# A change to a kernel

A Trainium2 kernel in raw Bass. Each change is traced through the code before it is run; then its result is given, and at the end why.

## The inputs

From the reference program:

~~~python
D_MODEL = 1024
BATCH = 1
SEQ = 256
DEPTH = 4
N_MIXERS = 3
N_A = (DEPTH + 2) // 3
N_B = (DEPTH + 1) // 3
N_C = DEPTH // 3
EPS = 1e-6
GM_CHUNK = 128
GM_GROUPS = 8
GM_INNER = 2 * D_MODEL
GM_GROUP_DIM = GM_INNER // GM_GROUPS
MLA_HEADS = 8
MLA_Q_RANK = D_MODEL // 4
MLA_KV_RANK = D_MODEL // 8
MLA_NOPE = 128
MLA_ROPE = 64
MLA_V = 128
ROPE_THETA = 10000.0
ATTN_BLOCK = 128
HG_HEADS = 8
HG_DK = 128
HG_DV = D_MODEL // HG_HEADS
HG_CHUNK = 64
FF_DIM = 2816
CONV_W = 3
DEPTH_2 = 2
D_MIX = D_MODEL
GROUP_DIM = 64
W_A = D_MIX // 4
W_SSD = D_MIX // 2
W_CONF = D_MIX - W_A - W_SSD
A_CONV = 3
SSD_HEAD_DIM = 64
SSD_HEADS = W_SSD // SSD_HEAD_DIM
SSD_GROUPS = 2
SSD_STATE = 128
SSD_CONV = 4
SSD_CHUNK = 128
SSD_XBC = W_SSD + 2 * SSD_GROUPS * SSD_STATE
CONF_KERNEL = 31
IN_COLS = 3 * W_A + W_SSD + SSD_XBC + SSD_HEADS + 2 * W_CONF
D_FF = ((8 * D_MODEL // 3 + 127) // 128) * 128
N_EXPERTS = 8
TOP_K = 2
D_FF_EXPERT = 7 * D_MODEL // 2
MOE_BLOCK = 128
EPS_2 = 1e-5
def setup_inputs(seed=0):
    out = dict(first_inputs(seed))
    for name, value in second_inputs(seed + 1).items():
        if name != "x":
            out[name + "_2"] = value
    return out
def setup_inputs(seed=0):
    import zlib
    import numpy as np
    out = dict(_drawn_inputs(seed))
    spreads = {}
    factors = {'conf_ln_g_2': 3.507,
     'conf_ln_b_2': 4.223,
     'norm_final_2': 8.125,
     'mla_q_norm_g': 3.006,
     'ssd_norm_w_2': 3.172,
     'norm_ffn_2': 2.934}
    for name, (base, spread) in spreads.items():
        noise = np.random.default_rng([zlib.crc32(name.encode()), seed]).standard_normal(out[name].shape)
        drawn = base * np.exp(spread * noise) if base else spread * noise
        out[name] = __import__('jax').numpy.asarray(drawn.astype(out[name].dtype))
    for name, factor in factors.items():
        out[name] = (out[name] * factor).astype(out[name].dtype)
    return out
~~~

## The kernel

This version passes the check below. Parts that the changes do not touch are left out, as marked.

~~~python
from contextlib import ExitStack
import concourse.bass as bass
from concourse import mybir
import numpy as np
F32 = mybir.dt.float32
I32 = mybir.dt.int32
ALU = mybir.AluOpType
ACT = mybir.ActivationFunctionType
AX_X = mybir.AxisListType.X
P = 128
TOK = 256
D = 1024
KD = D // P
DEPTH, DEPTH_2 = 4, 2
EPS, EPS_2 = 1e-6, 1e-5
FF = 2816
KF = FF // P
GM_INNER, GM_GROUPS = 2048, 8
KG = GM_INNER // P
HEADS = 8
Q_RANK, KV_RANK, NOPE, ROPE = 256, 128, 128, 64
# ... lines 22 to 34 left out
UP_CHUNKS = [(4, 512, 2), (4, 512, 2), (4, 512, 2), (2, 256, 1)]
UP_SLOTS, DOWN_SLOTS = 14, 7
SLOTS = UP_SLOTS + DOWN_SLOTS
SLOT = 4096
LEVELS = [128, 64, 32, 16, 8, 4, 2, 1]
NEG = -1e30
RING = 4
# ... lines 42 to 48 stand in the diff
    "hg_in": (16, 16), "hg_o": (4, 16), "ff_up": (KF, 16), "ff_down": (16, KF // 2),
    "hy_in": (12, 16), "hy_out": (4, 16), "sw_up": (KF, 16), "sw_down": (16, KF // 2),
}
# ... lines 52 to 84 left out
COL, NCOL = column_layout()
CONST = {"mask": 0, "ident": 8 * P, "tri": 9 * P, "neg": 10 * P, "ones": 11 * P, "sel": 13 * P,
         "iota": 21 * P, "prior": 22 * P, "expert": 22 * P + 8, "base": 22 * P + 16, "nth": 22 * P + 26}
NCONST = 22 * P + 36
class Count:
    def __init__(self, sem):
        self.sem = sem
        self.seen = {}
        self.made = 0
    def tick(self):
        self.made += 1
        return self.sem
    def own(self, eng):
        eng.wait_ge(self.sem, self.made)
    def wait(self, eng, n=1):
        self.seen[eng] = self.seen.get(eng, 0) + n
        eng.wait_ge(self.sem, self.seen[eng])
    def now(self, eng):
        return self.seen.get(eng, 0)
    def skip(self, eng, n):
        self.seen[eng] = self.seen.get(eng, 0) + n
def build(nc, ins, out, stages=STAGES):
    order = program_order(stages)
    first_slab, n = {}, 0
    for sec in order:
        first_slab[sec] = n
        n += SLABS[sec[0]][0]
    with ExitStack() as ctx:
        def sb(name, shape, dt=F32):
            return ctx.enter_context(nc.sbuf_tensor(name, shape, dt))
        def sem(name):
            return ctx.enter_context(nc.semaphore(name))
        ring = sb("ring", [P, RING, SLAB_TILES * P])
        X = sb("X", [P, KD, TOK])
        H = sb("H", [P, KD, TOK])
        T = sb("T", [P, KD, TOK])
        C = sb("C", [P, 4, 2, TOK])
        A = sb("A", [P, 32, TOK])
        B = sb("B", [P, 64, TOK])
        R = sb("R", [P, 2, TOK])
        MU = sb("MU", [P, TOK])
        posi = sb("posi", [P, TOK], I32)
        rt = sb("rt", [P, 6, 2, EXPERTS])
        vec = sb("vec", [P, NCOL])
# ... lines 129 to 135 stand in the diff
        wsbs = sb("wsbs", [P, 2 * GM_GROUPS * P])
        small = sb("small", [P, 64])
        lbs = sb("lbs", [P, 6, KD])
        passes = sb("passes", [P, 7, ENTRIES + 1])
        plan_i = sb("plan_i", [P, ENTRIES + 1], I32)
        ps = [ctx.enter_context(nc.psum_tensor(f"ps{i}", [P, 512], F32)) for i in range(8)]
# ... lines 142 to 144 left out
        ones = con[:, CONST["ones"]:CONST["ones"] + P]
        ones_wide = con[:, CONST["ones"]:CONST["ones"] + TOK]
        def V(name, i=0, n=1):
            return vec[:, COL[name] + i:COL[name] + i + n]
        def sel(h):
            return con[:, CONST["sel"] + h * P:CONST["sel"] + (h + 1) * P]
        w_ready = [sem(f"w_ready{b}") for b in range(RING)]
        vec_ready = sem("vec_ready")
        con_ready = sem("con_ready")
        in_ready = sem("in_ready")
        c_ready = sem("c_ready")
# ... lines 156 to 162 stand in the diff
        pe_done = Count(sem("pe_done"))
        free_act = sem("free_act")
        free_dve = sem("free_dve")
        act_step = Count(sem("act_step"))
        dve_step = Count(sem("dve_step"))
        act_done = Count(sem("act_done"))
        act_pe = Count(sem("act_pe"))
        dve_act = Count(sem("dve_act"))
        dve_pe = Count(sem("dve_pe"))
        h_ready = Count(sem("h_ready"))
        silu_done = Count(sem("silu_done"))
        g_ready = Count(sem("g_ready"))
# ... lines 175 to 183 left out
        side_copied = sem("side_copied")
        side_added = sem("side_added")
        put_done = sem("put_done")
# ... lines 187 to 192 stand in the diff
        def norm_of(kind, i):
            if kind == "final_1":
                return 0, None, X, COL["final_g"], None, None
            if kind == "final_2":
                return 1, None, H, COL["norm_final_2"], None, None
# ... lines 198 to 200 left out
            return 0, m, H, COL["ffn_g" if kind == "ffn" else "mix_g"] + i * KD, m + KD, m + 2 * KD
        def run(do):
            for kind, i in stages:
                if kind != "ada":
# ... lines 205 to 210 stand in the diff
        h_tok = B[:, 8:16, :].rearrange("p (t a) c -> p t (a c)", t=2)
        gathered = [B[:, 16:20, :].rearrange("p a (r c) -> p (a r) c", c=P),
# ... lines 213 to 249 left out
        before, total = {}, dict(freed)
        for sec in order:
# ... lines 252 to 259 stand in the diff
        def _(sp):
            sp.dma_start(vec[:, :], ins["vectors"]).then_inc(vec_ready, 16)
            sp.dma_start(cact[:, :], ins["c_rows"]).then_inc(c_ready, 16)
            sp.dma_start(X[:, :, :], ins["x"]).then_inc(in_ready, 16)
            sp.dma_start(con[:, :], ins["constants"]).then_inc(con_ready, 16)
            for n in range(ADA_FIRST // 2):
                sp.dma_start(B[:, 8 * n:8 * n + 8, :].rearrange("p (q a) t -> p q (a t)", q=2),
                             ins["w_ada"][2 * n:2 * n + 2].rearrange("q p k -> p q k")).then_inc(ada_first[n], 16)
            for name, use in order:
                n, tiles = SLABS[name]
                g0 = first_slab[(name, use)]
                src = ins["w_" + name]
# ... lines 272 to 294 left out
            def expert(r, e):
                for n in range(SLOTS):
# ... lines 297 to 302 left out
                    src = ins["w_moe_up"][e * UP_SLOTS + n] if n < UP_SLOTS else \
                        ins["w_moe_down"][e * DOWN_SLOTS + (n - UP_SLOTS)]
                    sp.dma_start(slot_of[b], src).then_inc(moe_ready[b], 16)
            sp.wait_ge(slab_done, slabs_before_moe)
# ... lines 307 to 313 left out
            h_ready.wait(sp, h_total)
            sp.dma_start(out, H[:, :, :]).then_inc(out_done, 16)
# ... lines 316 to 326 stand in the diff
            def slab_wait(g, r=0):
                pe.wait_ge(w_ready[g % RING], r * 16 + 16 * (g // RING + 1))
            def banks_back(sec):
                pe.wait_ge(free_act, before[sec]["act"])
                pe.wait_ge(free_dve, before[sec]["dve"])
            def bank_wait(sec, m, r=0):
                _, who = bank_uses(sec[0])
                pe.wait_ge({"act": free_act, "dve": free_dve}[who], r + (before[sec][who] + m - 3))
# ... lines 335 to 348 left out
            def gemm(sec, src, n=TOK, slabs=None):
                g0 = first_slab[sec]
                count = slabs or SLABS[sec[0]][0]
                banks_back(sec)
                s = 0
                if src is H:
                    slab_wait(g0)
                    bank_wait(sec, 0)
                    pair_as_made(ps[0], g0 % RING).then_inc(slab_done, 1)
                    for t in range(1, min(4, count)):
                        slab_wait(g0 + t)
                        bank_wait(sec, t)
                        pair(ps[t], (g0 + t) % RING, src, n).then_inc(slab_done, 1)
                    s = min(4, count)
                rounds = (count - s) // 4
                if rounds > 1:
                    with pe.Fori(0, rounds) as i:
                        for b in range(4):
                            slab_wait(g0 + s + b, i)
                            bank_wait(sec, s + b, i * 4)
                            pair(ps[b], (g0 + s + b) % RING, src, n).then_inc(slab_done, 1)
                    s += rounds * 4
                for t in range(s, count):
                    slab_wait(g0 + t)
                    bank_wait(sec, t)
                    pair(ps[t % 4], (g0 + t) % RING, src, n).then_inc(slab_done, 1)
# ... lines 375 to 462 left out
            def mla(i):
# ... lines 464 to 492 left out
                for b in range(4):
                    bank_wait(sec, 4 + b)
                    t, half = b // 2, b % 2
# ... lines 496 to 509 left out
                for h in range(HEADS):
# ... lines 511 to 521 left out
                    mm(ps[4 + h % 2][:, 0:TOK], v[:, 0, h * P:(h + 1) * P], pt[:, 0:256], start=True, stop=False)
                    mm(ps[4 + h % 2][:, P:TOK], v[:, 1, h * P:(h + 1) * P], pt[:, 256:384], start=False, stop=True)\
                        .then_inc(pe_done.sem, 1)
# ... lines 525 to 576 stand in the diff
                for n in range(4):
                    last = nc.tensor.transpose(ps[4][:, n * P:(n + 1) * P],
                                               B[:, 20 + n // 2, (n % 2) * P:(n % 2 + 1) * P], ident)
# ... lines 580 to 586 left out
                pe.wait_ge(free_act, before[("hy_out", i)]["act"])
                for g in range(SSD_GROUPS):
                    dst = ps[2 + g]
# ... lines 590 to 618 left out
            def moe(_):
# ... lines 620 to 651 left out
                def gather(hg_units, bank, half):
                    for k in range(4 * half, 4 * half + 4):
                        for t in range(2):
                            last = mm(ps[bank][:, (k % 4) * P:(k % 4) * P + hg_units * UNIT],
                                      h_tok[:, t, k * P:(k + 1) * P], place[:, t, 0:hg_units * UNIT],
                                      start=(t == 0), stop=(t == 1))
                    last.then_inc(side_done, 1)
# ... lines 659 to 689 left out
                def expert(r, hg, at, loop):
                    nu = units(r)
                    n = 0
                    for c, (slots, width, blocks) in enumerate(UP_CHUNKS):
                        per = KD // slots
                        for j in range(slots):
                            slot_ready(r, n)
                            slot = slot_of[n % 4]
# ... lines 698 to 720 left out
                    for q in range(DOWN_SLOTS):
                        slot_ready(r, n)
                        slot = slot_of[n % 4 if n < SLOTS - 1 else 4]
# ... lines 724 to 762 left out
        def _(act):
            af = nc.scalar.activation
            def step(ins):
                ins.then_inc(act_step.tick(), 1)
                act_step.own(act)
            def evac(sec, func, dst, count=None, m0=0):
                g0 = first_slab[sec] + m0
                count = count or SLABS[sec[0]][0]
                rounds = count // 4
                s = 0
                if rounds > 1:
                    with act.Fori(0, rounds) as i:
                        for b in range(4):
                            act.wait_ge(slab_done, i * 4 + (g0 + b + 1))
                            af(dst(i * 4 + b), ps[b][:, :], func).then_inc(free_act, 1)
                    s = rounds * 4
                for t in range(s, count):
                    act.wait_ge(slab_done, g0 + t + 1)
                    af(dst(t), ps[t % 4][:, :], func).then_inc(free_act, 1)
            def root(dst, src, n, e=0):
                return af(dst, src, ACT.Sqrt, bias=eps[:, e:e + 1], scale=1.0 / n)
            def tiles(buf, m0=0):
                return lambda m: buf[:, bass.ds(m * 2 + m0, 2), :].rearrange("p a t -> p (a t)")
# ... lines 786 to 820 left out
            def ffn(i):
                sec = ("ff_up", i)
                g0 = first_slab[sec]
                f0 = before[sec]["dve"]
                def one(m, b, i4):
                    act.wait_ge(slab_done, i4 + (g0 + b + 1))
                    act.wait_ge(free_dve, i4 + (f0 + b))
                    for half in range(2):
                        c = m * 8 + (COL["ff_conv"] + i * KF * 8 + half * 4)
                        ins = af(C[:, b % 4, half, :], ps[b % 4][:, half * TOK:(half + 1) * TOK], ACT.Identity,
                                 bias=vec[:, bass.ds(c + 3, 1)], scale=vec[:, bass.ds(c + 2, 1)])
# ... lines 832 to 848 left out
            def mla(_):
# ... lines 850 to 869 left out
                for b in range(4):
# ... lines 871 to 874 left out
                    af(B[:, 32 + 2 * b:34 + 2 * b, :].rearrange("p a t -> p (a t)"), ps[b][:, :], ACT.Copy)\
                        .then_inc(free_act, 1)
                for h in range(HEADS):
                    s = T[:, 2 * (h % 2):2 * (h % 2) + 2, :].rearrange("p a t -> p (a t)")
                    dve_act.wait(act)
                    o = 8 * (h % 2)
                    af(s[:, 0:P], s[:, 0:P], ACT.Exp, bias=small[:, o + 2:o + 3], accum_out=small[:, o + 4:o + 5])
                    af(s[:, P:384], s[:, P:384], ACT.Exp, bias=small[:, o + 3:o + 4],
                       accum_out=small[:, o + 5:o + 6]).then_inc(act_done.tick(), 1)
# ... lines 884 to 888 left out
                    af(T[:, 4 + 2 * (h % 2):6 + 2 * (h % 2), :].rearrange("p a t -> p (a t)")[:, 0:384],
                       ps[2 + h % 2][:, 0:384], ACT.Copy).then_inc(act_pe.tick(), 1)
                    pe_done.wait(act)
                    af(B[:, 40 + h, :], ps[4 + h % 2][:, 0:TOK], ACT.Copy).then_inc(act_pe.tick(), 1)
# ... lines 893 to 923 stand in the diff
                dve_act.wait(act)
                af(B[:, 12:20, :], B[:, 4:12, :], ACT.Silu).then_inc(act_pe.tick(), 1)
                af(B[:, 40:44, :], A[:, 6:10, :], ACT.Silu)
                af(A[:, 20:22, :], A[:, 20:22, :], ACT.Sigmoid).then_inc(act_done.tick(), 1)
                dve_act.wait(act)
                step(af(B[:, 20, :], B[:, 20, :], ACT.Exp))
                af(B[:, 20, :], B[:, 20, :], ACT.Ln, bias=ones[:, 0:1])
                af(small[:, 0:1], V("a_log", i), ACT.Exp).then_inc(act_done.tick(), 1)
                pe_done.wait(act)
                af(B[:, 22:24, :].rearrange("p a t -> p (a t)"), ps[4][:, :], ACT.Copy).then_inc(act_done.tick(), 1)
                pe_done.skip(act, 2)
                for h in range(SSD_HEADS):
                    dve_act.wait(act)
                    m = T[:, 4 + 2 * (h % 2):6 + 2 * (h % 2), :].rearrange("p a t -> p (a t)")[:, 0:384]
                    af(m, m, ACT.Exp).then_inc(act_done.tick(), 1)
# ... lines 939 to 945 left out
                for k in range(2):
                    ins = af(B[:, 62 + k, :], A[:, 2 + k, :], ACT.Silu, bias=V("conf_ln_b", i * 2 + k),
                             scale=V("conf_ln_g", i * 2 + k))
# ... lines 949 to 1008 left out
        def _(dve):
            tt, ts, stt = nc.vector.tensor_tensor, nc.vector.tensor_scalar, nc.vector.scalar_tensor_tensor
            def step(ins):
                ins.then_inc(dve_step.tick(), 1)
                dve_step.own(dve)
# ... lines 1014 to 1039 left out
            def norm(arg):
                _, shift, dst, gain, scale, gate = arg
# ... lines 1042 to 1051 left out
                act_done.wait(dve)
                step(nc.vector.reciprocal(R[:, 0, :], R[:, 0, :]))
                for k in range(KD):
# ... lines 1055 to 1058 left out
                    if shift is not None:
                        ins.then_inc(dve_act.tick(), 1)
# ... lines 1061 to 1064 left out
                        ins.then_inc(h_ready.sem, 1)
            def ada_tile(w, n):
# ... lines 1067 to 1075 stand in the diff
            def ada(_):
                dve.wait_ge(in_ready, 16)
# ... lines 1078 to 1080 left out
                act_done.wait(dve)
                for n in range(ADA_FIRST):
                    dve.wait_ge(ada_first[n // 2], 16)
                    ada_tile(B[:, 4 * n:4 * n + 4, :].rearrange("p a t -> p (a t)"), n).then_inc(ada_used, 1)
                ada_bias(0, ADA_FIRST)
            def gmlp(i):
                j = i // 3
                f0 = before[("gm_in", j)]["act"]
# ... lines 1089 to 1141 left out
            def ffn(i):
                sec = ("ff_up", i)
                def one(m):
                    dve.wait_ge(act_conv, i * KF + m + 1)
                    for d in (1, 2):
# ... lines 1147 to 1151 left out
                        if d == 1:
                            ins.then_inc(conv_step, 1)
                            dve.wait_ge(conv_step, i * KF + m + 1)
                    ins.then_inc(free_dve, 1)
                    dve.wait_ge(free_dve, before[sec]["dve"] + m + 1)
                    dve.wait_ge(silu_done.sem, silu_done.now(dve) + m + 1)
                    tt(A[:, m, :], C[:, m % 4, 0, :], C[:, m % 4, 1, :], ALU.mult).then_inc(g_ready.sem, 1)
# ... lines 1159 to 1172 stand in the diff
                s0 = silu_done.now(dve)
                with dve.Fori(0, KF // 4) as i:
                    for b in range(4):
                        dve.wait_ge(silu_done.sem, i * 4 + (s0 + b + 1))
                        tt(A[:, bass.ds(i * 4 + b, 1), :].rearrange("p a t -> p (a t)"), C[:, b, 0, :],
                           ps[b][:, TOK:512], ALU.mult).then_inc(free_dve, 1)
                for m in range(KF // 4 * 4, KF):
                    dve.wait_ge(silu_done.sem, s0 + m + 1)
                    tt(A[:, m, :], C[:, m % 4, 0, :], ps[m % 4][:, TOK:512], ALU.mult).then_inc(free_dve, 1)
                silu_done.skip(dve, KF)
                residual(("sw_down", 0), 4, False)
            def mla(_):
# ... lines 1185 to 1215 left out
                for h in range(HEADS):
# ... lines 1217 to 1231 left out
                    ts(s_[:, P:384], s_[:, P:384], small[:, o + 7:o + 8], None, ALU.mult).then_inc(dve_pe.tick(), 1)
# ... lines 1233 to 1236 left out
            def hgrn(_):
                lb = lbs[:, 0:4, :]
                src = vec[:, COL["hg_lb"]:COL["hg_lb"] + DEPTH * KD].rearrange("p (d k) -> p d k", d=DEPTH)
                step(tt(lbs[:, 4:6, :], src[:, 0:2, :], src[:, 2:4, :], ALU.max))
                step(tt(lbs[:, 4, :], lbs[:, 4, :], lbs[:, 5, :], ALU.max))
                tt(lb, src, lbs[:, 4:5, :].to_broadcast([P, 4, KD]), ALU.subtract).then_inc(dve_act.tick(), 1)
                act_done.wait(dve)
                step(tt(lbs[:, 4:6, :], lbs[:, 0:2, :], lbs[:, 2:4, :], ALU.add))
                step(tt(lbs[:, 4, :], lbs[:, 4, :], lbs[:, 5, :], ALU.add))
                step(nc.vector.reciprocal(lbs[:, 4, :], lbs[:, 4, :]))
# ... lines 1247 to 1312 stand in the diff
                    w = col(k)
                    if bias:
                        ins = ts(dst(k), src(k), vec[:, w + taps - 1:w + taps], vec[:, w + taps:w + taps + 1],
# ... lines 1316 to 1325 left out
            def hybrid(i):
                dve.wait_ge(free_act, before[("hy_in", i)]["act"] + 9)
# ... lines 1328 to 1407 left out
            def moe(_):
                lg, eq, one, two, l2, gt = [rt[:, n, :, :] for n in range(6)]
# ... lines 1410 to 1428 left out
                chosen, place_no, gate = facts[:, 0:2, :], facts[:, 2:4, :], facts[:, 4:6, :]
# ... lines 1430 to 1485 left out
                count = con[:, CONST["nth"]:CONST["nth"] + nm]
# ... lines 1487 to 1498 left out
                def mult(r, c):
                    nu, half = units(r), UP_CHUNKS[c][1] // 2
# ... lines 1501 to 1546 left out
def pairs(w):
    n = w.shape[1] // 256
    return w.reshape(KD, P, n, 256).transpose(2, 1, 0, 3).reshape(n, P, KD * 256)
# ... lines 1550 to 1555 left out
def lay_out(v):
# ... lines 1557 to 1569 left out
    r1, r2, z = w[:, :, 128:160], w[:, :, 160:192], zeros(Q_RANK, HEADS, 64)
    w = np.stack([w[:, :, :128], np.concatenate([r1, r2, z], 2), np.concatenate([r2, r1, z], 2)], 1)
    a["w_mla_qb"] = w.reshape(2, P, 3, 4, 2, P).transpose(2, 1, 3, 0, 4, 5).reshape(3, P, 16 * P)
    w = f["mla_w_kvb"][0].reshape(KV_RANK, HEADS, 2, 128).transpose(0, 2, 1, 3)
    a["w_mla_kvb"] = w.reshape(1, P, 16 * P)
    a["w_mla_o"] = pairs(f["mla_w_o"][0])
    w = f["hg_w_in"][0]
    a["w_hg_in"] = pairs(np.concatenate([w[:, :2048], w[:, 3072:], w[:, 2048:3072]], 1))
    a["w_hg_o"] = pairs(f["hg_w_o"][0])
    a["w_ff_up"] = np.concatenate([pairs(gate_and_value(w)) for w in f["ff_w_up"]])
    a["w_ff_down"] = np.concatenate([deep(w, KF // 2) for w in f["ff_w_down"]])
    hy = []
    for w in f["w_in_2"]:
        hy.append(pairs(np.concatenate([w[:, :2304], w[:, 2312:], w[:, 2304:2312], zeros(D, 120), zeros(D, P)], 1)))
    a["w_hy_in"] = np.concatenate(hy)
# ... lines 1585 to 1597 left out
    half = ROPE // 2
# ... lines 1599 to 1652 left out
    ins = {k: nc.dram_tensor(k, x.shape, _mybir.dt.from_np(x.dtype), kind="ExternalInput").ap()
           for k, x in arrays.items()}
# ... lines 1655 to 1659 left out
~~~

## The check

Each version is built for the chip and then run in the instruction-level simulator with its race detector on. The run must end, and the outputs must be finite and agree with the reference within bounds. A version can fail by a data race, a semaphore race, a deadlock, NaN or inf, wrong values, a read of memory that it has not written, or a refusal by the build. The simulator fills memory that was never written with NaN and refuses most reads of bytes that still belong to an earlier tile. The race detector takes semaphore waits and drains, with what follows from them, as order. Queue order serves between TensorE's matmuls and transposes, except in the row-tile case below; on another engine it does not order a compute instruction's write after an earlier compute instruction's read, whatever the distance. It also counts as data races, when nothing orders them, two engines on one PSUM bank and 32-partition quadrant, reads included; two matmuls from different row tiles of one tiling mode into one bank and quadrant; and two Pool instructions in which different Q7 cores both read or both write the same 16 partitions, the cores being counted from each operand's start partition. A wait on an engine's compute instruction covers its earlier compute instructions. Most reads of SBUF or PSUM bytes last written under another tensor's name are refused, padding included.

## Change 1, to the kernel above

~~~diff
--- before.py
+++ after.py
@@ -42,7 +42,8 @@
 SLAB_TILES = 16
 ADA_TILES = 6 * D // P
 ADA_FIRST = 16
-ADA_RING = 3
+ADA_RING = 4
+ADA_DEEP = 16
 SLABS = {
     "gm_in": (2 * GM_INNER // 256, 16), "gm_out": (8, 16),
     "mla_a": (3, 16), "mla_qb": (3, 16), "mla_kvb": (1, 16), "mla_o": (4, 16),
@@ -129,7 +130,6 @@
         con = sb("con", [P, NCONST])
         mod = sb("mod", [P, DEPTH * 48])
         cact = sb("cact", [P, D])
-        aw = sb("aw", [P, ADA_RING, D])
         acol = sb("acol", [P, KD])
         gcol = sb("gcol", [P, KD])
         eps = sb("eps", [P, 2])
@@ -156,7 +156,7 @@
         spatial_ready = sem("spatial_ready")
         positions_ready = sem("positions_ready")
         ada_first = [sem(f"ada_first{n}") for n in range(ADA_FIRST // 2)]
-        ada_ready = [sem(f"ada_ready{n}") for n in range(ADA_RING)]
+        ada_ready = [sem(f"ada_ready{n}") for n in range(ADA_DEEP)]
         ada_used = sem("ada_used")
         out_done = sem("out_done")
         slab_done = sem("slab_done")
@@ -187,6 +187,9 @@
         y_done = sem("y_done")
         eps_ready = sem("eps_ready")
         sv_free = Count(sem("sv_free"))
+        att_free = sem("att_free")
+        hg_squared = Count(sem("hg_squared"))
+        hg_gated = Count(sem("hg_gated"))
         y_made = Count(sem("y_made"))
         CREDIT = 4
         freed = {"act": CREDIT, "dve": CREDIT}
@@ -205,6 +208,18 @@
                     do["norm"](norm_of(kind, i))
                 if not kind.startswith("final"):
                     do[kind](i)
+        ada_early = [A[:, 16 + 4 * n:20 + 4 * n, :].rearrange("p a t -> p (a t)") for n in range(ADA_RING)]
+        ada_late = [B[:, 4 * n:4 * n + 4, :].rearrange("p a t -> p (a t)") for n in range(ADA_DEEP)]
+        ADA_LATE = ADA_TILES - ADA_FIRST
+        def ada_place(q):
+            if q < ADA_LATE:
+                return ada_early[q % ADA_RING], ada_ready[q % ADA_RING], 16 * (q // ADA_RING + 1)
+            b = (q - ADA_LATE) % ADA_DEEP
+            early = ADA_LATE // ADA_RING if b < ADA_RING else 0
+            return ada_late[b], ada_ready[b], 16 * (early + (q - ADA_LATE) // ADA_DEEP + 1)
+        hg_e = [B[:, 24 + 8 * n:32 + 8 * n, :] for n in range(3)]
+        att = B[:, 48:60, :].rearrange("p a c -> p (a c)").rearrange("p (h r c) -> p h r c", h=HEADS, r=3)
+        att_t = B[:, 48:60, :].rearrange("p a c -> p (a c)").rearrange("p (h c) -> p h c", h=HEADS)
         v_tok = B[:, 0:16, :].rearrange("p (t a) c -> p t (a c)", t=2)
         ws_tok = B[:, 40:48, :].rearrange("p (t a) c -> p t (a c)", t=2)
         sv_row = B[:, 32:40, :].rearrange("p a (r c) -> p (a r) c", c=P)
@@ -252,8 +267,6 @@
             before[sec] = dict(total)
             banks, who = bank_uses(sec[0])
             total[who] += banks
-            if sec[0] == "hg_in":
-                total["act"] += 4
         before["moe"] = total
         slabs_before_moe = n
         @block.sync
@@ -316,11 +329,20 @@
             sp.wait_ge(out_done, 16)
         @block.gpsimd
         def _(pool):
-            for q in range(DEPTH * ADA_TILES - ADA_FIRST):
+            pool.wait_ge(ada_used, ADA_FIRST // 2)
+            for q in range(ADA_LATE):
                 if q >= ADA_RING:
                     pool.wait_ge(ada_used, ADA_FIRST + q - ADA_RING + 1)
-                pool.dma_start(aw[:, q % ADA_RING, :], ins["w_ada"][ADA_FIRST + q])\
-                    .then_inc(ada_ready[q % ADA_RING], 16)
+                buf, ready, _ = ada_place(q)
+                pool.dma_start(buf, ins["w_ada"][ADA_FIRST + q]).then_inc(ready, 16)
+            for i in range(DEPTH - 1):
+                pool.wait_ge(slab_done, first_slab[("ff_up", i)])
+                for n in range(ADA_TILES):
+                    q = ADA_LATE + i * ADA_TILES + n
+                    if n >= ADA_DEEP:
+                        pool.wait_ge(ada_used, ADA_FIRST + q - ADA_DEEP + 1)
+                    buf, ready, _ = ada_place(q)
+                    pool.dma_start(buf, ins["w_ada"][ADA_FIRST + q]).then_inc(ready, 16)
         @block.tensor
         def _(pe):
             mm = nc.tensor.matmul
@@ -525,52 +547,78 @@
                 act_pe.wait(pe)
                 gemm(("mla_o", 0), B[:, 40:48, :])
             def hgrn(i):
-                sec = ("hg_in", 0)
-                gemm(sec, H, slabs=12)
-                g0 = first_slab[sec] + 12
-                for b in range(4):
-                    slab_wait(g0 + b)
-                    bank_wait(sec, 12 + b)
-                    for t in range(2):
+                sec, g0 = ("hg_in", 0), first_slab[("hg_in", 0)]
+                gemm(sec, H, slabs=8)
+                iv = A[:, 24:32, :].rearrange("p (t a) c -> p t (a c)", t=2)
+                def half(m, j):
+                    if j == 0:
+                        slab_wait(g0 + m)
+                        bank_wait(sec, m)
+                    slot = (g0 + m) % RING
+                    for k in range(KD):
+                        if m < 12:
+                            a, w = H[:, k, j * P:(j + 1) * P], ring[:, slot, k * 256:(k + 1) * 256]
+                        else:
+                            a, w = ring[:, slot, k * 256 + j * P:k * 256 + j * P + P], H[:, k, :]
+                        last = mm(ps[m % 4][:, j * TOK:(j + 1) * TOK], a, w, start=(k == 0), stop=(k == KD - 1))
+                    if j:
+                        last.then_inc(slab_done, 1)
+                def products(n):
+                    if n < 0:
+                        pe.wait_ge(free_act, before[sec]["act"] + 8)
+                    else:
+                        dve_pe.wait(pe)
+                        pe.wait_ge(att_free, n + 1)
+                    for h in range(HEADS):
+                        if n == 0:
+                            e = hg_e[0]
+                            last = mm(ps[4 + h // 4][:, (h % 4) * P:(h % 4 + 1) * P], e[:, h, 0:P], e[:, h, P:TOK],
+                                      start=True, stop=True)
+                            continue
+                        for t in range(2):
+                            o = (h % 2) * TOK + t * P
+                            k, q = (B[:, h, :], A[:, h, :]) if n < 0 else (hg_e[n % 3][:, h, :], hg_e[n % 3][:, h, :])
+                            last = mm(ps[4 + h // 2][:, o:o + P], k[:, t * P:(t + 1) * P], q[:, t * P:(t + 1) * P],
+                                      start=True, stop=True)
+                    last.then_inc(pe_done.sem, 1)
+                def outputs():
+                    pe.wait_ge(att_free, len(LEVELS) + 1)
+                    for h in range(HEADS):
+                        o = (h % 2) * TOK
+                        mm(ps[4 + h // 2][:, o:o + TOK], iv[:, 0, h * P:(h + 1) * P], att_t[:, h, 0:TOK],
+                           start=True, stop=False)
+                        last = mm(ps[4 + h // 2][:, o + P:o + TOK], iv[:, 1, h * P:(h + 1) * P], att_t[:, h, TOK:384],
+                                  start=False, stop=True)
+                        if h % 2:
+                            last.then_inc(pe_done.sem, 1)
+                def squares():
+                    for b in range(4):
+                        hg_squared.wait(pe)
+                        dve_pe.wait(pe)
+                        mm(ps[4 + b][:, :], ones, B[:, 8 + 2 * b:10 + 2 * b, :], start=True, stop=True)\
+                            .then_inc(pe_done.sem, 1)
+                behind = {0: -1, 1: 0, 2: 1, 3: 2, 5: 3, 6: 4, 8: 5, 9: 6, 10: 7}
+                for p in range(16):
+                    half(8 + p // 2, p % 2)
+                    if p in behind:
+                        products(behind[p])
+                    elif p == 12:
+                        outputs()
+                    elif p == 13:
+                        squares()
+                sec, g0 = ("hg_o", 0), first_slab[("hg_o", 0)]
+                pe.wait_ge(free_dve, before[sec]["dve"])
+                for m in range(4):
+                    slab_wait(g0 + m)
+                    pe.wait_ge(free_act, before[sec]["act"] - 3 + m)
+                    for j in range(2):
                         for k in range(KD):
-                            last = mm(ps[b][:, t * TOK:(t + 1) * TOK], H[:, k, t * P:(t + 1) * P],
-                                      ring[:, (g0 + b) % RING, k * 256:(k + 1) * 256],
-                                      start=(k == 0), stop=(k == KD - 1))
+                            if m == 0 and j == 0 and k % 2 == 0:
+                                y_made.wait(pe)
+                            last = mm(ps[m][:, j * TOK:(j + 1) * TOK],
+                                      ring[:, (g0 + m) % RING, k * 256 + j * P:k * 256 + j * P + P],
+                                      B[:, 32 + k, :], start=(k == 0), stop=(k == KD - 1))
                     last.then_inc(slab_done, 1)
-                for n, L in enumerate(LEVELS + [0]):
-                    if L:
-                        dve_pe.wait(pe)
-                    if n:
-                        dve_pe.wait(pe)
-                    for h in range(HEADS):
-                        q, k = (B[:, 32 + h, :], B[:, 40 + h, :]) if L else (A[:, h, :], B[:, h, :])
-                        if L == 128:
-                            last = mm(ps[4 + h // 4][:, (h % 4) * P:(h % 4 + 1) * P], k[:, 0:P], q[:, P:TOK],
-                                      start=True, stop=True)
-                        else:
-                            for t in range(2):
-                                o = (h % 2) * TOK + t * P
-                                last = mm(ps[4 + h // 2][:, o:o + P], k[:, t * P:(t + 1) * P],
-                                          q[:, t * P:(t + 1) * P], start=True, stop=True)
-                    last.then_inc(pe_done.sem, 1)
-                dve_pe.wait(pe, 2)
-                pe.wait_ge(free_act, before[("hg_in", 0)]["act"] + 16)
-                iv = A[:, 24:32, :].rearrange("p (t a) c -> p t (a c)", t=2)
-                att = B[:, 48:60, :].rearrange("p a c -> p (a c)").rearrange("p (h c) -> p h c", h=HEADS)
-                for h in range(HEADS):
-                    o = (h % 2) * TOK
-                    mm(ps[h // 2][:, o:o + TOK], iv[:, 0, h * P:(h + 1) * P], att[:, h, 0:TOK],
-                       start=True, stop=False)
-                    last = mm(ps[h // 2][:, o + P:o + TOK], iv[:, 1, h * P:(h + 1) * P], att[:, h, TOK:384],
-                              start=False, stop=True)
-                    if h % 2:
-                        last.then_inc(pe_done.sem, 1)
-                dve_pe.wait(pe)
-                for b in range(4):
-                    last = mm(ps[4 + b][:, :], ones, B[:, 8 + 2 * b:10 + 2 * b, :], start=True, stop=True)
-                last.then_inc(pe_done.sem, 1)
-                dve_pe.wait(pe)
-                gemm(("hg_o", 0), B[:, 32:40, :])
             def hybrid(i):
                 gemm(("hy_in", i), H)
                 dve_pe.wait(pe)
@@ -893,31 +941,77 @@
             def hgrn(_):
                 dve_act.wait(act)
                 af(lbs[:, 0:4, :], lbs[:, 0:4, :], ACT.Exp).then_inc(act_done.tick(), 1)
-                evac(("hg_in", 0), ACT.Copy, tiles(A), count=12)
-                act.wait_ge(free_act, before[("hg_in", 0)]["act"] + 12)
-                af(A[:, 8:16, :], A[:, 8:16, :], ACT.Sigmoid).then_inc(act_done.tick(), 1)
-                g0 = first_slab[("hg_in", 0)] + 12
+                g0 = first_slab[("hg_in", 0)]
                 iv = A[:, 24:32, :].rearrange("p (t a) c -> p t (a c)", t=2)
-                for b in range(4):
-                    act.wait_ge(slab_done, g0 + b + 1)
-                    af(iv[:, :, b * TOK:(b + 1) * TOK], ps[b][:, :].rearrange("p (t c) -> p t c", t=2), ACT.Copy)\
+                def pair_out(m, func, dst):
+                    act.wait_ge(slab_done, g0 + m + 1)
+                    af(dst, ps[m % 4][:, :], func).then_inc(free_act, 1)
+                def two(k):
+                    return A[:, k:k + 2, :].rearrange("p a t -> p (a t)")
+                def exp(n):
+                    dve_act.wait(act)
+                    af(hg_e[n % 3], hg_e[n % 3], ACT.Exp).then_inc(act_done.tick(), 1)
+                def inputs(m):
+                    act.wait_ge(slab_done, g0 + m + 1)
+                    b = m - 8
+                    af(iv[:, :, b * TOK:(b + 1) * TOK], ps[m % 4][:, :].rearrange("p (t c) -> p t c", t=2), ACT.Copy)\
                         .then_inc(free_act, 1)
+                def take(n):
+                    pe_done.wait(act)
+                    if n == 0:
+                        for b in range(2):
+                            ins = af(att[:, 4 * b:4 * b + 4, 1, :], ps[4 + b][:, :].rearrange("p (h c) -> p h c", c=P),
+                                     ACT.Copy)
+                    else:
+                        L = LEVELS[n]
+                        for lo in range(0, P, 2 * L):
+                            for b in range(4):
+                                src = ps[4 + b][lo:lo + L, :].rearrange("p (h t c) -> p h t c", t=2, c=P)
+                                ins = af(att[lo:lo + L, 2 * b:2 * b + 2, 0:3:2, lo + L:lo + 2 * L],
+                                         src[:, :, :, lo + L:lo + 2 * L], ACT.Copy)
+                    ins.then_inc(att_free, 1)
+                for m in range(4):
+                    pair_out(m, ACT.Sigmoid, two(8 + 2 * m))
                 dve_act.wait(act)
                 af(B[:, 8:16, :], B[:, 8:16, :], ACT.Ln).then_inc(act_done.tick(), 1)
-                for _ in LEVELS:
-                    dve_act.wait(act)
-                    step(af(B[:, 24:32, :], B[:, 24:32, :], ACT.Abs))
-                    af(B[:, 24:32, :], B[:, 24:32, :], ACT.Exp, scale=-1.0).then_inc(act_done.tick(), 1)
-                pe_done.skip(act, len(LEVELS) + 1)
+                pair_out(4, ACT.Copy, two(0))
+                pair_out(5, ACT.Copy, two(2))
+                exp(0)
+                pair_out(6, ACT.Copy, two(4))
+                exp(1)
+                pair_out(7, ACT.Copy, two(6))
+                pe_done.skip(act, 1)
+                inputs(8)
+                take(0)
+                exp(2)
+                take(1)
+                inputs(9)
+                exp(3)
+                take(2)
+                exp(4)
+                inputs(10)
+                exp(5)
+                inputs(11)
+                exp(6)
+                pair_out(12, ACT.Copy, two(16))
+                exp(7)
+                pe_done.skip(act, 5)
+                pair_out(13, ACT.Copy, two(18))
                 for b in range(4):
                     pe_done.wait(act)
-                    af(B[:, 2 * b:2 * b + 2, :].rearrange("p a t -> p (a t)"), ps[b][:, :], ACT.Copy)\
-                        .then_inc(free_act, 1)
-                af(B[:, 24:32, :], A[:, 16:24, :], ACT.Silu)
-                pe_done.wait(act)
+                    af(B[:, 8 + 2 * b:10 + 2 * b, :].rearrange("p a t -> p (a t)"), ps[4 + b][:, :], ACT.Square)\
+                        .then_inc(hg_squared.tick(), 1)
+                af(B[:, 24:28, :], A[:, 16:20, :], ACT.Silu)
+                pair_out(14, ACT.Silu, B[:, 28:30, :].rearrange("p a t -> p (a t)"))
                 for b in range(4):
-                    ins = root(B[:, 16 + 2 * b:18 + 2 * b, :].rearrange("p a t -> p (a t)"), ps[4 + b][:, :], P)
-                ins.then_inc(act_done.tick(), 1)
+                    pe_done.wait(act)
+                    ins = af(B[:, 16 + 2 * b:18 + 2 * b, :].rearrange("p a t -> p (a t)"), ps[4 + b][:, :], ACT.Ln,
+                             bias=eps[:, 0:1], scale=1.0 / P)
+                step(ins)
+                for b in range(4):
+                    af(B[:, 16 + 2 * b:18 + 2 * b, :], B[:, 16 + 2 * b:18 + 2 * b, :], ACT.Exp, scale=-0.5)\
+                        .then_inc(act_done.tick(), 1)
+                pair_out(15, ACT.Silu, B[:, 30:32, :].rearrange("p a t -> p (a t)"))
             def hybrid(i):
                 evac(("hy_in", i), ACT.Copy, tiles(A))
                 act.wait_ge(free_act, before[("hy_in", i)]["act"] + SLABS["hy_in"][0])
@@ -1067,9 +1161,9 @@
                 return stt(out=w, in0=w, scalar=1.0, in1=cact[:, :], op0=ALU.mult, op1=ALU.mult,
                            accum_out=mod[:, n:n + 1])
             def ada_next(n):
-                q = n - ADA_FIRST
-                dve.wait_ge(ada_ready[q % ADA_RING], 16 * (q // ADA_RING + 1))
-                ada_tile(aw[:, q % ADA_RING, :], n).then_inc(ada_used, 1)
+                buf, ready, count = ada_place(n - ADA_FIRST)
+                dve.wait_ge(ready, count)
+                ada_tile(buf, n).then_inc(ada_used, 1)
             def ada_bias(lo, hi):
                 dve.wait_ge(ada_used, hi)
                 step(tt(mod[:, lo:hi], mod[:, lo:hi], V("ada_b", lo, hi - lo), ALU.add))
@@ -1159,14 +1253,15 @@
                 n = (i + 1) * ADA_TILES
                 for m in range(KF):
                     one(m)
-                    if i + 1 < DEPTH and m < KF - 2:
-                        ada_next(n + m)
+                    if i + 1 < DEPTH and 0 < m < KF - 1:
+                        ada_next(n + 2 * m - 2)
+                        ada_next(n + 2 * m - 1)
                 silu_done.skip(dve, KF)
                 def between(m):
-                    if i + 1 < DEPTH:
-                        for t in range(n + KF - 2 + 7 * m, n + KF - 2 + 7 * (m + 1)):
+                    if i + 1 < DEPTH and m < 2:
+                        for t in range(n + 40 + 4 * m, n + 44 + 4 * m):
                             ada_next(t)
-                        if m == 3:
+                        if m == 1:
                             ada_bias(n, n + ADA_TILES)
                 residual(("ff_down", i), 4, True, between)
             def swiglu(_):
@@ -1247,66 +1342,86 @@
                 step(tt(lbs[:, 5, :], lbs[:, 1, :], lbs[:, 2, :], ALU.add))
                 step(tt(lbs[:, 0, :], lbs[:, 5, :], lbs[:, 4, :], ALU.mult))
                 step(ts(lbs[:, 1, :], lbs[:, 0, :], -1.0, 1.0, ALU.mult, ALU.add))
-                act_done.wait(dve)
-                for k in range(KD):
-                    ins = ts(B[:, 8 + k, :], A[:, 8 + k, :], lbs[:, 1, k:k + 1], lbs[:, 0, k:k + 1],
-                             ALU.mult, ALU.add)
+                f0 = before[("hg_in", 0)]["act"]
+                for m in range(4):
+                    dve.wait_ge(free_act, f0 + m + 1)
+                    for k in range(2 * m, 2 * m + 2):
+                        ins = ts(B[:, 8 + k, :], A[:, 8 + k, :], lbs[:, 1, k:k + 1], lbs[:, 0, k:k + 1],
+                                 ALU.mult, ALU.add)
                 step(ins)
                 ts(B[:, 0:8, :], B[:, 8:16, :], -1.0, 1.0, ALU.mult, ALU.add).then_inc(dve_act.tick(), 1)
+                nc.vector.memset(att_t[:, :, :], 0.0)
                 act_done.wait(dve)
                 for k in range(KD):
                     ins = nc.vector.tensor_tensor_scan(B[:, 16 + k, :], ones_wide, B[:, 8 + k, :], 0.0,
                                                        ALU.mult, ALU.add)
                 step(ins)
-                att = B[:, 48:60, :].rearrange("p a c -> p (a c)").rearrange("p (h r c) -> p h r c", h=HEADS, r=3)
                 bc = B[:, 16:24, :].rearrange("p a c -> p (a c)")
-                dd = B[:, 24:32, :].rearrange("p a c -> p (a c)")
-                def gather(n):
+                kc = B[:, 0:8, :].rearrange("p a c -> p (a c)")
+                qc = A[:, 0:8, :].rearrange("p a c -> p (a c)")
+                def halves(ap, L):
+                    v = ap.rearrange("p (g l) -> p g l", l=2 * L)
+                    return v[:, :, 0:L], v[:, :, L:2 * L], v[:, :, L - 1:L].to_broadcast([P, 8 * TOK // (2 * L), L])
+                def differences(n):
+                    left, right, mid = halves(bc, LEVELS[n])
+                    to_left, to_right, _ = halves(hg_e[n % 3].rearrange("p a c -> p (a c)"), LEVELS[n])
+                    if n >= 3:
+                        dve.wait_ge(att_free, n - 1)
+                    tt(to_left, mid, left, ALU.subtract)
+                    tt(to_right, right, mid, ALU.subtract).then_inc(dve_act.tick(), 1)
+                def decayed(n):
+                    left, right, _ = halves(hg_e[n % 3].rearrange("p a c -> p (a c)"), LEVELS[n])
+                    act_done.wait(dve)
+                    tt(left, left, halves(kc, LEVELS[n])[0], ALU.mult)
+                    tt(right, right, halves(qc, LEVELS[n])[1], ALU.mult).then_inc(dve_pe.tick(), 1)
+                def take(n):
                     pe_done.wait(dve)
+                    o = CONST["mask"] + (n - 1) * P if n >= 0 else CONST["mask"] + 7 * P
+                    m = con[:, o:o + P].bitcast(I32).rearrange("p (o q c) -> p o q c", o=1, q=1)\
+                        .to_broadcast([P, 2, 2, P])
+                    for b in range(4):
+                        ins = nc.vector.copy_predicated(att[:, 2 * b:2 * b + 2, 0:3:2, :], m,
+                                                        ps[4 + b][:, :].rearrange("p (h t c) -> p h t c", t=2, c=P))
+                    ins.then_inc(att_free, 1)
+                differences(0)
+                differences(1)
+                dve.wait_ge(free_act, f0 + 8)
+                for n in range(len(LEVELS)):
+                    decayed(n)
                     if n == 0:
-                        for b in range(2):
-                            ins = nc.vector.tensor_copy(att[:, 4 * b:4 * b + 4, 1, :],
-                                                        ps[4 + b][:, :].rearrange("p (h c) -> p h c", c=P))
-                        ins.then_inc(dve_pe.tick(), 1)
-                        return
-                    m = con[:, CONST["mask"] + (n - 1) * P:CONST["mask"] + n * P]
-                    m = m.rearrange("p (o c) -> p o c", o=1).to_broadcast([P, 4, P])
-                    for b in range(4):
-                        ins = tt(T[:, 2 * b:2 * b + 2, :].rearrange("p a (r c) -> p (a r) c", c=P),
-                                 ps[4 + b][:, :].rearrange("p (r c) -> p r c", c=P), m, ALU.mult)
-                    ins.then_inc(dve_pe.tick(), 1)
-                    dve_pe.own(dve)
-                    t4 = T[:, :, :].rearrange("p h (r c) -> p h r c", c=P)
-                    if n == 1:
-                        step(nc.vector.tensor_copy(att[:, :, 0:3:2, :], t4))
+                        take(-1)
+                    elif n <= 3:
+                        pe_done.skip(dve, 1)
                     else:
-                        ins = tt(att[:, :, 0:3:2, :], att[:, :, 0:3:2, :], t4, ALU.add)
-                        if n == len(LEVELS):
-                            ins.then_inc(dve_pe.tick(), 1)
-                        else:
-                            step(ins)
-                for n, L in enumerate(LEVELS):
-                    g = 8 * TOK // (2 * L)
-                    bv = bc.rearrange("p (g l) -> p g l", l=2 * L)
-                    if n:
-                        dve_pe.own(dve)
-                    tt(dd.rearrange("p (g l) -> p g l", l=2 * L), bv,
-                       bv[:, :, L - 1:L].to_broadcast([P, g, 2 * L]), ALU.subtract).then_inc(dve_act.tick(), 1)
-                    if n:
-                        gather(n - 1)
+                        take(n - 1)
+                    if n + 2 < len(LEVELS):
+                        differences(n + 2)
+                take(len(LEVELS) - 1)
+                pe_done.skip(dve, 4)
+                for b in range(4):
+                    hg_squared.wait(dve)
+                    nc.vector.tensor_copy(B[:, 2 * b:2 * b + 2, :].rearrange("p a t -> p (a t)"), ps[4 + b][:, :])\
+                        .then_inc(dve_pe.tick(), 1)
+                dve_pe.own(dve)
+                pe_done.skip(dve, 4)
+                def gate(b):
+                    o = B[:, 2 * b:2 * b + 2, :]
+                    stt(out=o, in0=o, scalar=V("hg_norm"), in1=B[:, 24 + 2 * b:26 + 2 * b, :], op0=ALU.mult, op1=ALU.mult)\
+                        .then_inc(hg_gated.tick(), 1)
+                def finish(b):
                     act_done.wait(dve)
-                    tt(B[:, 32:40, :], A[:, 0:8, :], B[:, 24:32, :], ALU.mult)
-                    tt(B[:, 40:48, :], B[:, 0:8, :], B[:, 24:32, :], ALU.mult).then_inc(dve_pe.tick(), 1)
-                gather(len(LEVELS) - 1)
-                gather(len(LEVELS))
-                dve.wait_ge(free_act, before[("hg_in", 0)]["act"] + 20)
-                tt(B[:, 8:16, :], B[:, 0:8, :], B[:, 0:8, :], ALU.mult).then_inc(dve_pe.tick(), 1)
-                pe_done.skip(dve, 5)
-                act_done.wait(dve)
-                step(nc.vector.reciprocal(B[:, 16:24, :], B[:, 16:24, :]))
-                step(stt(out=B[:, 0:8, :], in0=B[:, 0:8, :], scalar=V("hg_norm"), in1=B[:, 16:24, :],
-                         op0=ALU.mult, op1=ALU.mult))
-                tt(B[:, 32:40, :], B[:, 0:8, :], B[:, 24:32, :], ALU.mult).then_inc(dve_pe.tick(), 1)
+                    tt(B[:, 32 + 2 * b:34 + 2 * b, :], B[:, 2 * b:2 * b + 2, :], B[:, 16 + 2 * b:18 + 2 * b, :], ALU.mult)\
+                        .then_inc(y_made.tick(), 1)
+                dve.wait_ge(free_act, f0 + 15)
+                for b in range(3):
+                    gate(b)
+                hg_gated.own(dve)
+                for b in range(3):
+                    finish(b)
+                dve.wait_ge(free_act, f0 + 16)
+                gate(3)
+                hg_gated.own(dve)
+                finish(3)
                 residual(("hg_o", 0), 1, True)
             def causal_conv(dst, src, n, col, taps, bias):
                 for k in range(n):
~~~

### Trace

1. Hunks in order.
   - Constants: `ADA_RING` goes 3 to 4 and `ADA_DEEP = 16` is new. `aw` is removed and `ada_ready` has 16 semaphores.
   - New semaphores: `att_free`, `hg_squared`, `hg_gated`.
   - New views: `ada_early` on A[16:32], `ada_late` on B[0:64], `hg_e` on B[24:48], `att` on B[48:60].
   - The extra `total["act"] += 4` for `hg_in` goes.
   - The Pool DMA loop is rewritten.
   - PE `hgrn`: slabs 8 to 15 are computed by halves, woven with level products on banks 4-7.
   - ACT `hgrn`: a new evacuation order, with three `take` copies.
   - DVE: `ada_next`, the tile schedule in `ffn`, and all of `hgrn` after the bounds.

2. Space. `aw` took 3*4096 bytes per partition and nothing new is allocated, so SBUF use shrinks. The `ada_late` slots are 16*4 = 64 tiles of B, exactly B's size. `ada_early` ends at tile 32 of A.

3. Does `ffn` consume 48 tiles? m = 1 gives n+0 and n+1, m = 20 gives n+38 and n+39, and `between` gives n+40..43 and n+44..47. That is 48 in order, and `ada_bias` then waits for `ada_used` >= n+48. It fits.

4. Pool into B. `pool.wait_ge(slab_done, first_slab[("ff_up", i)])` passes when the mixer's last projection is complete. For `hgrn` PE has by then waited for four `y_made`, which cover the DVE reads of B, and through them ACT. Later trips wait for `ada_used` of q-16. 48 is a multiple of 16, so slots line up across layers; the first 16 of a layer are covered by the prior `ada_bias` through norm, PE and `slab_done`. The DVE memset of `att` comes after `ada_bias` waited for all tiles. Ordered.

5. Counts of `ada_ready[0..3]`: early use gives 32/4 = 8 rounds, so the first late one waits for 16*9 = 144. The formula gives that. Can the q = 28 and q = 32 DMAs be in flight together on `ada_ready[0]`? Pool's last early wait shows only tiles to q = 27 used; whether DVE uses q = 28..31 before `gm_out` ends lies in left-out `gmlp` lines, as does its use of A[16:32]. No finding rests on them.

6. Bank credits in `hgrn`, with f0 = `before[("hg_in", 0)]["act"]`. Frees are pairs 0-7, inputs 8-11 and pairs 12-15, 16 in all, matching the removed +4. `bank_wait(sec, m)` needs f0+m-3, the release of pair m-4. For `hg_o`, PE waits f0+16-3+m = f0+13+m, the release of slab 12+m on bank m. Correct.

7. `pe_done`: products -1..7 give 9, outputs 4, squares 4, total 17. ACT: skip 1, takes 3, skip 5, waits 4 and 4 = 17. DVE: take(-1) 1, skips 3, takes 3..7 5, skips 4 and 4 = 17. `dve_pe`: 8 `decayed` and 4 copies against 8 and 4 PE waits. `dve_act`: 2 + 8 on both sides. `act_done`: 1 + 1 + 8 + 4 on both sides. All meet.

8. Is there a cycle? PE p = 1 issues products(0), needing decayed(0) and `att_free` 1 from DVE take(-1), whose products were issued at p = 0. p = 2 needs ACT take(0), issued after inputs(8), available since p = 1. p = 3 needs exp(2) and take(1). Middle trip: p = 6 needs decayed(4) and `att_free` 5. exp(4) precedes inputs(10), and DVE take(3) follows products(3) of p = 5. p = 10 needs decayed(7); exp(7) follows pair 12, done at p = 9. Outputs need `att_free` 9, the last DVE take. squares need `hg_squared`, after pair 13 of p = 11. It progresses.

9. `hg_e` reuse: differences(3) overwrites slot 0 after `att_free` >= 2, which take(0) gives after products(0) finished. In general take(n-3) brings n-1. `att` writes pass from one engine to the other through PE. Squares read banks on ACT before DVE's copy, held by `hg_squared`; PE overwrites after `dve_pe`. No bank overlap appears.

10. Does `outputs` see all of `iv`? inputs(11) is ahead of exp(7) on ACT; DVE waited for exp(7), and PE for DVE. Closed by `act_done.wait(dve)` in `decayed`.

11. ACT writes A[18:20] in `pair_out(13, ACT.Copy, two(18))` and reads it in `af(B[:, 24:28, :], A[:, 16:20, :], ACT.Silu)`. No wait on f0+14 lies between, and the outputs' `pe_done` can predate pair 13. Four Square instructions intervene. The Trainium skill's page on VectorE reports a stale same-engine read only with nothing between, and one intervening op removed it; that is a VectorE measurement, and it also mentions a ScalarE accumulator case. This stays a possible race, not a certain one.

12. New arithmetic: the left half is mid minus left and the right half is right minus mid of a falling cumulative log, both at most 0, so dropping Abs keeps the exponentials at most 1. `take` partitions start at 0 for L = 64 and at 0 and 64 for L = 32. `copy_predicated` has one PSUM data input and an SBUF mask. The inverse root became Ln then Exp with scale -0.5, the same value.

13. Which columns does each slab hold? Before, `evac(... count=12)` put slabs 8-11 in A[16:24], which went through Silu as the gate, while slabs 12-15 became token-major `iv`. Now PE's `if m < 12` makes slabs 8-11 token-major, `inputs(8)`..`inputs(11)` write them to `iv`, and slabs 12-15 go to Silu. The roles of the two groups are exchanged.

14. Is the weight layout exchanged too? The printed line is `a["w_hg_in"] = pairs(np.concatenate([w[:, :2048], w[:, 3072:], w[:, 2048:3072]], 1))`, and no hunk touches it. Each block is 256 columns, so slabs 8-11 hold w[:, 3072:4096] (gate) and slabs 12-15 hold w[:, 2048:3072] (value). Is the fetch order permuted instead? No hunk touches the sync engine's loop, and PE indexes `g0 + m` in ring order.

15. Consequence: `iv` receives the gate projection and Silu receives the value projection. Attention is applied to wrong vectors and the normalised output is gated by wrong ones. Everything stays finite, but layer 2's mixer adds a different term to X, which flows through to the output.

16. Ranking. The exchanged columns are certain on every schedule and give finite wrong numbers. The pair 13 to Silu read and the unseen `gmlp` overlap are possible races that would be reported earlier if the detector counts them. The forecast is wrong values.

Verdict before the run: it gives wrong values (chance of passing: 4 in 100).

### Result

The version failed with a data race.

~~~text
RaceCondition: Single-core race (core 0)
READ(A) without proper synchronization with prior op WRITE(A) which is Activation instruction #302, but this READ is only synchronized with Activation instructions through #301.
Prior Instruction I-14235 : ACT Activation wait:S[slab_done]>=125 out=[dt.float32@A_set+4608:[[8192, 128], [1, 512]]] in=[dt.float32@ps1_set:[[512, 128], [1, 512]], 0, 1, 0] func=ActivationFunctionType.Copy  update:S[free_act]++1
Current Instruction I-14244 : ACT Activation out=[dt.float32@B_set+6144:[[16384, 128], [1, 1024]]] in=[dt.float32@A_set+4096:[[8192, 128], [1, 1024]], 0, 1, 0] func=ActivationFunctionType.Silu 
~~~

## Trying a fix

Step 11 found it: Silu I-14244 reads A[16:20], last written by Copy I-14235, Activation #302, while the order reaches only #301. A wait for f0+14 on `free_act` supplies it. Steps 13 and 14 give a second fault, `w_hg_in` columns in the old order; both are mended.

~~~diff
--- before.py
+++ after.py
@@ -1002,4 +1002,5 @@
                     af(B[:, 8 + 2 * b:10 + 2 * b, :].rearrange("p a t -> p (a t)"), ps[4 + b][:, :], ACT.Square)\
                         .then_inc(hg_squared.tick(), 1)
+                act.wait_ge(free_act, before[("hg_in", 0)]["act"] + 14)
                 af(B[:, 24:28, :], A[:, 16:20, :], ACT.Silu)
                 pair_out(14, ACT.Silu, B[:, 28:30, :].rearrange("p a t -> p (a t)"))
@@ -1690,5 +1691,5 @@
     a["w_mla_o"] = pairs(f["mla_w_o"][0])
     w = f["hg_w_in"][0]
-    a["w_hg_in"] = pairs(np.concatenate([w[:, :2048], w[:, 3072:], w[:, 2048:3072]], 1))
+    a["w_hg_in"] = pairs(w)
     a["w_hg_o"] = pairs(f["hg_w_o"][0])
     a["w_ff_up"] = np.concatenate([pairs(gate_and_value(w)) for w in f["ff_w_up"]])
~~~

Pair 13 makes the fourteenth increment of `free_act` in this section, on the engine that then waits, so the wait orders both gate copies and cannot block. With `pairs(w)`, slabs 8-11 carry the value columns and slabs 12-15 the gate columns, with shapes and counts unchanged. What remains is a race later in `hgrn` or in the reuse of B by the Pool DMAs that the early stop hid. The printed waits appear to order those, so a pass is expected. Chance of passing: 84 in 100.

The patched version gave wrong values.

~~~text
output 0 (1, 256, 1024): relative error 9.897e-01 (under 2e-2 is asked for); farthest at (0, 64, 811): 20.574758529663086 for -21.438634872436523
~~~

### A second try, on top of the first

The race is gone, and a wrong order of columns that it hid now shows: the first try's `pairs(w)` fell short, moving only slabs 8-15. ACT begins with `pair_out(m, ACT.Sigmoid, two(8 + 2 * m))`, so slabs 0-3 land in A[8:16], the forget gate; slabs 4-7 follow with Copy through `two(0)` to `two(6)` into A[0:8], the query. Before change 1, `tiles(A)` put slabs 0-3 in A[0:8] and only A[8:16] got the Sigmoid. A slab holds 256 columns, so slabs 0-3 still carry w[:, :1024], the query, and slabs 4-7 w[:, 1024:2048], the gate. The two projections are exchanged, finite and wrong. A repair has to put 1024:2048 first, then :1024. Changing the layout keeps the early Sigmoid and Ln that the new ACT order needs.

~~~diff
--- before.py
+++ after.py
@@ -1691,5 +1691,5 @@
     a["w_mla_o"] = pairs(f["mla_w_o"][0])
     w = f["hg_w_in"][0]
-    a["w_hg_in"] = pairs(w)
+    a["w_hg_in"] = pairs(np.concatenate([w[:, 1024:2048], w[:, :1024], w[:, 2048:]], 1))
     a["w_hg_o"] = pairs(f["hg_w_o"][0])
     a["w_ff_up"] = np.concatenate([pairs(gate_and_value(w)) for w in f["ff_w_up"]])
~~~

All four groups now match their destinations: gate columns to A[8:16], query to A[0:8], values to `iv`, output gate to Silu. The array keeps its shape, so no count, wait or space total changes, and the previous run reached the comparison without a race. The level masks, the split of takes, the Ln and Exp root and the tile schedule recount correctly. A further numeric slip in left-out lines is the remaining risk, and it weighs little. Chance of passing: 94 in 100.

The patched version passed the check.

The last run confirms both patches together: no race is reported and the values agree; the patched version was not run on a chip. The patches cure both faults. The layout line was tested only on top of the wait. The wait gives up only ACT's freedom to begin the Silu before pair 13's completion has been counted. The second forecast's recount of the level masks rests on their contents, in left-out lines.

## Why change 1 failed

By the check, semaphore waits and drains order accesses on ACT; queue order does not. Before the change, `act.wait_ge(free_act, before[("hg_in", 0)]["act"] + 12)` came after all twelve evacuations, the gate columns among them, and so covered the later Silu as well. Change 1 removed that wait, and no other wait ahead of the Silu reaches pair 13's Copy.

The second rule is that a host-side weight order and the destinations of its slabs form one contract. Change 1 altered all four destinations and left `w_hg_in` as it was.

Harm from the race on a chip is not settled. The Trainium skill's VectorE page reports stale same-engine reads between adjacent instructions, and that one intervening DVE op removed it. Here four Squares intervene, and the engine is ScalarE, so that measurement decides nothing here.

The trace in hindsight. Step 11 found the exact pair and the missing wait, then called it "a possible race, not a certain one". It measured the gap by what a chip might show. With no wait reaching pair 13, the check's rule made the report certain. Step 16 therefore ranked it below the wrong values, although a race stops the run first. Listing the removed wait for 12 releases with the other removed lines would have settled the matter.

Steps 13 to 15 named a second fault that is sound but incomplete: the exchange of slabs 0-3 with 4-7 went unseen. The first try inherited that gap and its run gave wrong values; the patched version, with all four groups reordered, passed. Comparing the destination of every slab before and after, and not only those of the groups whose code looked different, would have found both exchanges.

To carry over. When a change to the code of an engine other than TensorE drops a wait on that engine's own semaphore, check for each later read of a buffer written there that some wait or drain, or what follows from one, reaches the last writer; under this check such a gap is a certain failure, however many instructions lie between. When it reorders evacuations, compare every slab's destination with the host's weight layout.
